# A change to a kernel

A Trainium2 kernel in raw Bass. Each change is traced through the code before it is run; then its result is given, and at the end why.

## The inputs

From the reference program:

~~~python
D_MODEL = 1024
BATCH = 1
SEQ = 256
DEPTH = 2
PLE_DIM = 256
N_HEADS = 16
HEAD_DIM = 64
ATT_DIM = N_HEADS * HEAD_DIM
NSA_KV_HEADS = 4
NSA_KV_DIM = NSA_KV_HEADS * HEAD_DIM
CMP_BLOCK = 32
CMP_STRIDE = 16
CMP_HIDDEN = 256
SEL_BLOCK = 64
SEL_TOPN = 16
WINDOW = 512
NSA_Q_BLOCK = 64
NSA_PROJ = ATT_DIM + 6 * NSA_KV_DIM + 3 * N_HEADS
MOBA_KV_HEADS = 4
MOBA_KV_DIM = MOBA_KV_HEADS * HEAD_DIM
MOBA_BLOCK = 256
MOBA_TOPK = 3
MOBA_Q_BLOCK = 16
N_GROUPS = 4
EXPERTS_PER_GROUP = 8
N_EXPERTS = N_GROUPS * EXPERTS_PER_GROUP
TOPK_IN_GROUP = 2
D_EXPERT = 128
NORM_EPS = 1e-6
FORCED_SCORE = 1e9
DEPTH_2 = 4
N_MIXERS = 3
N_SUB = 3
D_FF = 2816
MACARON_W = 0.5
N_A = (DEPTH_2 + 2) // 3
N_B = (DEPTH_2 + 1) // 3
N_C = DEPTH_2 // 3
N_A_VRES = max(N_A - 1, 0)
RW_HEAD = 64
RW_HEADS = D_MODEL // RW_HEAD
RW_DECAY_LORA = max(32, int(round(1.8 * D_MODEL ** 0.5 / 32)) * 32)
RW_AAA_LORA = max(32, int(round(1.8 * D_MODEL ** 0.5 / 32)) * 32)
RW_GN_EPS = 64e-5
MB_GROUPS = 8
def setup_inputs(seed=0):
    out = dict(first_inputs(seed))
    for name, value in second_inputs(seed + 1).items():
        if name != "x":
            out[name + "_2"] = value
    return out
def setup_inputs(seed=0):
    import zlib
    import numpy as np
    out = dict(_drawn_inputs(seed))
    spreads = {}
    factors = {'a_ck_pos': 3.877,
     'k_norm_shared': 2.956,
     'b_q_norm': 2.739,
     'moe_b_expert': 2.916,
     'rw_w1_2': 8.0,
     'rw_w2_2': 8.0,
     'rw_a0_2': 8.0,
     'rw_k_k_2': 4.356,
     'rw_k_a_2': 4.149,
     'rw_ln_w_2': 7.653,
     'rw_ln_b_2': 8.0,
     'rw_v0_2': 8.0,
     'rw_v1_2': 3.424,
     'rw_v2_2': 3.397,
     'mb_conv_b_2': 8.0,
     'mb_D_2': 5.038,
     'mb_norm_g_2': 5.744,
     'sw_q_norm_2': 8.0,
     'sw_k_norm_2': 8.0,
     'sw_sinks_2': 200.0}
    for name, (base, spread) in spreads.items():
        noise = np.random.default_rng([zlib.crc32(name.encode()), seed]).standard_normal(out[name].shape)
        drawn = base * np.exp(spread * noise) if base else spread * noise
        out[name] = jnp.asarray(drawn.astype(out[name].dtype))
    for name, factor in factors.items():
        out[name] = (out[name] * factor).astype(out[name].dtype)
    return out
~~~

## The kernel

This version passes the check below. Parts that the changes do not touch are left out, as marked.

~~~python
# ... lines 1 to 4 stand in the diff
from concourse.alu_op_type import AluOpType as ALU
F32 = mybir.dt.float32
FR = mybir.dt.float32r
I32 = mybir.dt.int32
ACT = mybir.ActivationFunctionType
AX = mybir.AxisListType
T = 256
D = 1024
KD = 8
SLOT = 3072
NSLOT = 4
PIECE = 1024
NPIECE = 8
# ... lines 18 to 24 left out
    cols, at = {}, 0
# ... lines 26 to 81 left out
        at = self.cols
# ... lines 83 to 86 left out
        at = self.size
# ... lines 88 to 92 left out
        for at, rows, cols, fn in self.params:
# ... lines 94 to 97 left out
        for at, rows, cols, fn in self.chunks:
# ... lines 99 to 148 left out
        self.sem, self.count, self.value, self.counted = sem, 0, {}, False
    def up(self, *events, by=1):
        self.count += by
        for event in events:
            self.value[event] = self.count
        return self.sem, by
# ... lines 155 to 160 left out
    def then_inc(self, sem, by):
        return self
# ... lines 163 to 165 left out
    def wait_ge(self, sem, value):
        if self.real is not None and value > self.seen.get(sem.name, 0):
            self.real.wait_ge(sem, value)
            self.seen[sem.name] = value
# ... lines 170 to 214 left out
        self.at, self.off, self.rows, self.cols, self.dst, self.freed = at, off, rows, cols, dst, []
class Piece:
    def __init__(self, at, raw, hi, lo, chunk, by, old, after):
        self.at, self.raw, self.hi, self.lo, self.chunk = at, raw, hi, lo, chunk
        self.by, self.old, self.after = by, old, after
# ... lines 220 to 226 left out
        self.ms, self.pieces, self.due = ms, pieces, due
class Lin:
    def __init__(self, st, name, kt, groups):
        self.st, self.name, self.kt, self.groups = st, name, kt, groups
# ... lines 231 to 233 left out
class Stage:
    pass
def build_program(nc, stop=None):
# ... lines 237 to 241 left out
    def sb(name, cols, dt=F32, rows=128):
        return ctx.enter_context(nc.sbuf_tensor(name, [rows, cols], dt))
    signals = []
    def signal(name):
        signals.append(Signal(ctx.enter_context(nc.semaphore(name))))
        return signals[-1]
    product, scored, turned, summed, small = (signal(n) for n in ("product", "scored", "turned", "summed", "small"))
    w_hi, x_hi, a_out, a_step = (signal(n) for n in ("w_hi", "x_hi", "a_out", "a_step"))
    w_lo_v, x_lo, v_out, x_new, v_ada, v_step = (
        signal(n) for n in ("w_lo_v", "x_lo", "v_out", "x_new", "v_ada", "v_step"))
    w_lo_g, g_step = signal("w_lo_g"), signal("g_step")
# ... lines 253 to 273 left out
    with ExitStack() as other:
        def sc(name, cols, dt):
            return other.enter_context(nc.sbuf_tensor(name, [128, cols], dt))
# ... lines 277 to 280 left out
        hx = sc("hx", 4096, FR)
    with ExitStack() as other:
        other.enter_context(nc.sbuf_tensor("below_hz", [128, 4096], F32))
# ... lines 284 to 298 left out
    in_hx = lambda k: (Hh[:, k, :], Hl[:, k, :])
# ... lines 300 to 332 left out
        at = len(chunks)
# ... lines 334 to 342 left out
    def piece(raw, c, slot, by, after):
        at = npieces[0]
        npieces[0] += 1
        n = 1
        for d in raw.shape[1:]:
            n *= d
        hi, lo = (wp[:, (2 * slot + j) * PIECE:(2 * slot + j) * PIECE + n] for j in range(2))
        if len(raw.shape) == 3:
            hi, lo = (a.rearrange("p (k n) -> p k n", k=raw.shape[1]) for a in (hi, lo))
        p = Piece(at, raw, hi, lo, c, by, slot_user.get(slot), after)
        slot_user[slot] = p
        c.freed += [({"v": w_lo_v, "g": w_lo_g}[who], ("piece", at)) for who in by]
        return p
    class Weights:
# ... lines 357 to 363 left out
        def one(self, raw, c):
            slot = self.slots[self.n % len(self.slots)]
            self.n += 1
            by = "g" if self.lead and self.n % 2 else "vg" if self.share else "v"
            return piece(raw, c, slot, by, self.after), slot
        def pieces(self, specs):
# ... lines 370 to 397 left out
        def take(self, n):
            early = []
            if len(self.ahead) < n:
                early = self.more(max(n, len(self.slots)) - len(self.ahead))
# ... lines 402 to 404 left out
        def lin(self, name):
            N, K, _ = self.specs[self.si]
            self.si += 1
            parts, groups, done = max(1, K // 1024), [], 0
            while done < N // 128:
                got, early = self.take(parts)
# ... lines 411 to 415 left out
        def tokens(self):
            got, early = self.take(self.specs[self.si][1] // 512)
# ... lines 418 to 420 left out
    def split_hi(e, pieces):
        for p in pieces:
            if p.after is not None:
                e.wait_ge(*p.after[0][p.after[1]])
            if p.old is not None:
                e.wait_ge(*product["used", p.old.at])
            e.wait_ge(*landed(p.chunk))
            e.act(p.hi, p.raw, ACT.Copy).then_inc(*w_hi.up(("piece", p.at)))
    def split_lo_v(e, pieces):
        for p in pieces:
            if "v" in p.by:
                e.wait_ge(*w_hi["piece", p.at])
                e.tt(p.share(p.lo, "v"), p.share(p.raw, "v"), p.share(p.hi, "v"), ALU.subtract).then_inc(
                    *w_lo_v.up(("piece", p.at)))
    def split_lo_g(e, pieces):
        for p in pieces:
            if "g" in p.by:
                e.wait_ge(*w_hi["piece", p.at])
                e.tt(p.share(p.lo, "g"), p.share(p.raw, "g"), p.share(p.hi, "g"), ALU.subtract).then_inc(
                    *w_lo_g.up(("piece", p.at)))
    def split_ready(e, p):
        e.wait_ge(*w_hi["piece", p.at])
        if "v" in p.by:
            e.wait_ge(*w_lo_v["piece", p.at])
        if "g" in p.by:
            e.wait_ge(*w_lo_g["piece", p.at])
    def mm3(e, out, w, x, start, stop):
        e.mm(out, w[0], x[0], start, False, skip=True)
        e.mm(out, w[0], x[1], False, False, skip=True)
        return e.mm(out, w[1], x[0], False, stop, skip=True)
    def lin_pe(e, lin, x, ready, freed, behind=lambda m: None):
        for g in lin.groups:
            for n, m in enumerate(g.ms):
# ... lines 454 to 456 left out
                for part, p in enumerate(g.pieces):
                    split_ready(e, p)
                    for k in range(kk):
                        c = part * kk + k
                        sig, event = ready(c)
# ... lines 462 to 468 left out
    def squares_dve(e, lin, dst, at=0):
# ... lines 470 to 474 left out
    def squares_act(e, lin, dst, sq3, at=0):
        for g in lin.groups:
            split_hi(e, g.due)
# ... lines 478 to 480 left out
    def only_split(split):
        def run(e, lin):
# ... lines 483 to 499 stand in the diff
                      ALU.add).then_inc(*x_new.up((lin.st, m), (lin.st, lin.name, m)))
# ... lines 501 to 511 left out
    def norm_act(e, st):
        for k in range(KD):
            e.wait_ge(*x_new[st - 1, k])
# ... lines 515 to 528 left out
        ps = bk.take(e, (st, "scale"), (v_out, (st, "scale")))
# ... lines 530 to 604 left out
    def ada_dve(e, i):
        w = ada[i][2].dst.rearrange("p (k n) -> p k n", k=8)
        acc = [ada_acc[:, n * 384:(n + 1) * 384] for n in range(2)]
        for k in range(2, 8):
            if k < 4:
                e.wait_ge(*a_step["ada", i, k % 2])
            else:
                e.wait_ge(*v_ada["part", i, k - 2])
            e.stt(acc[k % 2], w[:, k, :], cact[:, k:k + 1], acc[k % 2], ALU.mult, ALU.add).then_inc(
                *v_ada.up(("part", i, k), ("read", i)))
        e.wait_ge(*v_ada["part", i, 7])
        e.tt(acc[0], acc[0], acc[1], ALU.add).then_inc(*v_ada.up(("acc", i)))
    def ada_pe(e, i):
        ps = bk.take(e, ("ada", i), (v_ada, ("mods", i)))
# ... lines 619 to 621 left out
        ins.then_inc(*summed.up(("ada", i)))
    def ada_mods_dve(e, i):
        l, c, _ = ada[i]
# ... lines 625 to 644 stand in the diff
                fetch(("v", "vg", "g"))
            if u % 2 and pend is not None:
                g.summed[u], pend = pend, None
            if u >= first and u != first and u + 1 < units or first == u == 0:
                fetch(("v", "vg", "g"))
            if u % 2 == 0 and u >= first:
                pend = g.ada[u] = plan_ada()
            if first == u > 0:
                fetch(("v", "vg", "g"))
        assert len(g.pieces) == units
        return g
# ... lines 656 to 658 left out
    def part(halves, c):
        return [a[:, c:c + 128] for a in halves]
    def glu_pe(e, g, ready, hooks=(), cw=None):
        st = g.st
        bk.use([4, 5, 6, 7])
# ... lines 664 to 669 stand in the diff
                    for sig, event in ready(k):
                        e.wait_ge(*sig[event])
                    ins = mm3(e, ps[:, b * T:(b + 1) * T], part((p.hi, p.lo), k * 128), in_hx(k), k == 0, k == KD - 1)
                ins.then_inc(*product.up(("used", p.at), *([key] if b else [])))
        def spread(u):
# ... lines 675 to 677 left out
            e.mm(ps[:, 0:T], row_spread(u, 32), cw, True, True).then_inc(*summed.up(key))
        def down(u):
            p = g.pieces[u][2]
            split_ready(e, p)
            e.wait_ge(*x_lo[st, "hid", u])
# ... lines 683 to 704 left out
    def glu_act(e, g, hooks=(), cw=False):
        st = g.st
# ... lines 707 to 721 left out
        for u in range(g.units):
            if u < len(hooks):
# ... lines 724 to 729 stand in the diff
                for n in range(0 if u == g.first else u, u + 1):
                    hidden(n)
            if u == g.first > 0:
                split_hi(e, g.pieces[u + 1])
    def glu_dve(e, g, finish, hooks=(), cw=False):
        st = g.st
        def hidden(u):
            n = u % 3
            ps = bank(st, "glu", u)
            if cw:
# ... lines 740 to 748 left out
                e.wait_ge(*summed[st, "cw", u])
# ... lines 750 to 754 left out
            e.tt(el[n], sg[n], eh[n], ALU.subtract).then_inc(*x_lo.up((st, "hid", u)))
        for u in range(g.units):
            if u < len(hooks):
# ... lines 758 to 763 stand in the diff
                for n in range(0 if u == g.first else u, u + 1):
                    hidden(n)
            if u == g.first > 0:
                split_lo_v(e, g.pieces[u + 1])
            if u in g.summed:
                ada_mods_dve(e, g.summed[u])
        for m in range(8):
            e.wait_ge(*product[st, "down", g.units - 1, m | 1])
            finish(m, pb[m // 2][:, (m % 2) * T:(m % 2 + 1) * T])
# ... lines 773 to 778 stand in the diff
            sig, event = ready(k)
            e.wait_ge(*sig[event])
            ins = e.mm(ps[base:base + 16, 0:n], half_select(k), sq3[:, k, :], k == 0, k == count - 1)
        ins.then_inc(*summed.up((key, "sum")))
    def head_var_dve(e, key, base, n, mult, add, op1=ALU.add):
        e.wait_ge(*summed[key, "sum"])
        e.wait_ge(*v_step.last)
        ps = bank(key, "sum")[base:base + 16, 0:n]
# ... lines 787 to 790 left out
    def head_spread_pe(e, key, k, rows, base, n, root, freed):
        ps = bk.take(e, (key, "spread", k), freed)
        e.wait_ge(*v_step[root])
        e.mm(ps[:, 0:n], half_spread(k, base), rows, True, True).then_inc(*summed.up((key, "spread", k)))
# ... lines 795 to 798 left out
    class Unit:
        def __init__(self, h, q, k, bias, v, sink=None, gate=None, first=True, last=True, extra=(), q_key=None, k_key=None,
                     ready=()):
# ... lines 802 to 871 left out
    def attention_dve(e, st, units, off, bias_ready=None):
        for i in range(len(units) + 5):
# ... lines 874 to 906 left out
            if m is not None:
                e.wait_ge(*x_hi[st, "o", m])
                e.tt(Hl[:, m, :], bank(st, "o", m)[:, 0:T], Hh[:, m, :], ALU.subtract).then_inc(*x_lo.up((st, "o", m)))
    def alibi_pool(e, st, bias):
        e.wait_ge(*x_new[st - 1, 7])
        for h in range(16):
            e.ts(bias[h], C("dist"), -SLOPES[HEADS[h]], None, ALU.mult).then_inc(*g_step.up((st, "bias")))
    def copied_act(e, lin, dst):
        for g in lin.groups:
            split_hi(e, g.due)
# ... lines 917 to 929 stand in the diff
        dup = lambda a: (lambda I, n0, n1: dup_heads(W(a, a + 256)(I))[:, n0:n1])
        cut = lambda a: (lambda I, n0, n1: W(a + n0, a + n1)(I))
        w = Weights(st, (5, 6, 7), (x_new, (st - 1, 7)), (512, D, dup(1024)), (512, D, dup(1280)), (256, D, cut(1536)),
                    (256, D, cut(2048)), (D, D, lambda I, n0, n1: head_cols(W(0, 1024)(I))[:, n0:n1]))
# ... lines 934 to 946 left out
        l_out = w_out.lin("out")
# ... lines 948 to 961 left out
        units = []
        for h in range(16):
            g, r = HEADS[h] // 4, slice(64 * (h % 2), 64 * (h % 2) + 64)
            for b, (name, v_) in enumerate(vv):
                units.append(Unit(
# ... lines 967 to 971 left out
                    ready=[(a_out, (st, name, 1)), (v_out, (st, "pc", 1, 3))]))
# ... lines 973 to 1114 left out
        def act(e):
# ... lines 1116 to 1132 left out
            for qb in range(2):
                if qb == 0:
                    tokens_act(e, "vW", vW, 256, ACT.Copy)
                e.wait_ge(*v_step[st, "cdiff", qb])
# ... lines 1137 to 1154 stand in the diff
                        ahead=early, later=(x_lo, (st, "o", 7)))
        l_out = w_out.lin("out")
        qT, kT, vv = v3(wk, 0, 8, T), v3(wk, 2048, 2, T), v3(wk, 2560, 2, T)
        ksq = vv
        units = []
        for h in range(16):
            g, r = HEADS[h] // 4, slice(64 * (h % 2), 64 * (h % 2) + 64)
            units.append(Unit(h, qT[r, h // 2, :], kT[r, g // 2, :], bias(h),
                              lambda kb, g=g: vv[:, kb, g * 64:(g + 1) * 64], sink=sinks(h) if sinks else None,
                              q_key=((st, "q"), "unit", h // 2), k_key=((st, "k"), "unit", g // 2),
                              ready=[(a_out, (st, "v", 1))]))
# ... lines 1166 to 1199 left out
        def act(e):
            squares_act(e, l_k, kT, ksq)
            squares_act(e, l_q, qT, Q3)
            for tb in range(2):
                e.wait_ge(*product[st, "v", tb])
                if tb == 0:
                    e.wait_ge(*summed[(st, "k"), "sum"])
# ... lines 1207 to 1218 stand in the diff
        S = stage(st)
        offs = [3072, 3456] + [8192 + h * 384 for h in range(14)]
        bias = [wk[:, o:o + 384] for o in offs]
        A = grouped(st, (6, 7), lambda I: np.asarray(I["w_kv_shared"]), lambda I: np.asarray(I["b_w_q"])[0], in_hx, "kv",
                    in_hz, "q", 8192 + 14 * 384, lambda I: np.asarray(I["b_w_out"])[0], (7, 6, 5, 4, 3, 2), 1,
                    ("b_q", "k_shared"), lambda h: bias[h], None, (st, "bias"))
        def pe(e):
# ... lines 1226 to 1232 stand in the diff
            scaled_dve(e, st, "q", Zl, lambda k: pc("ln_mix1", k))
# ... lines 1234 to 1246 stand in the diff
    def swa(st, l):
        S = stage(st)
        W = lambda a, b: (lambda I: np.asarray(I["sw_w_qkv_2"])[0][:, a:b])
        A = grouped(st, range(3, 8), W(1024, 1536), W(0, 1024), in_hx, "h", in_hx, "h", 3072,
                    lambda I: np.asarray(I["sw_w_o_2"])[0], range(3, 8), 3, ("sw_q", "sw_k"), lambda h: C("swa"),
                    lambda h: pc("sinks", h), None)
        def pe(e):
# ... lines 1254 to 1260 stand in the diff
            adaln_dve(e, st, l, 1, True)
# ... lines 1262 to 1282 stand in the diff
            o += n
# ... lines 1284 to 1298 left out
        ready = lambda k: [(x_lo, (st, "h", k))]
# ... lines 1300 to 1371 left out
        def dve(e):
# ... lines 1373 to 1377 left out
            def norm_and_logits():
# ... lines 1379 to 1384 left out
                e.wait_ge(*summed[st, "lg"])
# ... lines 1386 to 1396 left out
            def finish(m, ps):
# ... lines 1398 to 1408 stand in the diff
                split_hi(e, G_.pieces[2])
                for name, a in (("ge", ge), ("e2", e2)):
                    e.wait_ge(*v_step[st, name])
# ... lines 1412 to 1431 stand in the diff
        def dve(e):
            adaln_gains_dve(e, st, l, s)
            norm_sums_dve(e, st)
            norm_dve(e, st)
            adaln_dve(e, st, l, s, True)
            e.ts(gs[:, 8:16], mods[:, l * 72 + s * 24 + 16:l * 72 + s * 24 + 24], 0.5, None, ALU.mult).then_inc(
                *v_step.up((st, "half")))
            def finish(m, ps):
                e.wait_ge(*v_step[st, "half"])
                e.stt(X3[:, m, :], ps, gs[:, 8 + m:9 + m], X3[:, m, :], ALU.mult, ALU.add).then_inc(*x_new.up((st, m)))
# ... lines 1442 to 1460 stand in the diff
            lin_pe(e, l_gate, in_hx, lambda c: (x_lo, (st, "h", c)), a_out)
# ... lines 1462 to 1474 stand in the diff
                    e.tt(Q3[:, m, :], Q3[:, m, :], bank(st, "proj", m)[:, 0:T], ALU.mult).then_inc(
                        *v_out.up((st, "proj", m)))
# ... lines 1477 to 1483 stand in the diff
            for g in l_gate.groups:
                split_hi(e, g.due)
# ... lines 1486 to 1506 stand in the diff
                        later=(summed, (st, "squares")))
        l_out = w_out.lin("out")
# ... lines 1509 to 1518 left out
        dst = lambda c: xsT[:, c, :] if c < 16 else (BT if c < 24 else CT)[:, c % 8, :]
        yh, yl = (lambda m: (Hh, Zh)[m // 8][:, m % 8, :]), (lambda m: (Hl, Zl)[m // 8][:, m % 8, :])
        ready = lambda c: (x_lo, (st, "h", c))
# ... lines 1522 to 1572 left out
        def pe(e):
# ... lines 1574 to 1595 left out
            for h in range(34):
# ... lines 1597 to 1618 left out
                for m in ([(h - 5) // 2] if h >= 5 and h % 2 else []) + ([15] if h == 33 else []):
# ... lines 1620 to 1623 left out
                    if m == 15:
                        ins.then_inc(*summed.up((st, "squares")))
            bk.use(range(8))
            for g in range(8):
                ps = bk.take(e, (st, "root", g), (v_out, (st, "root", g)))
                e.wait_ge(*v_step[st, "group root"])
                e.mm(ps[:, 0:T], row_spread(g, 8), hr[0:8, :], True, True).then_inc(*summed.up((st, "root", g)))
            lin_pe(e, l_out, lambda m: (yh(m), yl(m)), low_ready, x_new)
# ... lines 1632 to 1638 stand in the diff
            adaln_dve(e, st, l, 1, True)
# ... lines 1640 to 1698 left out
            def low(m):
                if m % 2 == 0:
                    e.wait_ge(*x_hi[st, "o", m])
                    e.tt(yl(m), xsT[:, m, :], yh(m), ALU.subtract).then_inc(*x_lo.up((st, "o", m)))
            for g in range(8):
                e.wait_ge(*summed[st, "root", g])
# ... lines 1705 to 1710 left out
            gated_dve(e, l_out, l)
        def act(e):
# ... lines 1713 to 1719 stand in the diff
            def silu(c):
                e.wait_ge(*v_step[st, "conv", c])
                e.act(dst(c), acc[c % 3], ACT.Silu).then_inc(*a_step.up((st, "silu", c)))
            for g in l_conv.groups:
                split_hi(e, g.due)
# ... lines 1725 to 1741 left out
            for h in range(34):
# ... lines 1743 to 1745 left out
                if h >= 2 and h % 2:
                    m = (h - 2) // 2
                    e.wait_ge(*g_step[st, "y", m])
                    e.act(zT[:, m, :], xsT[:, m, :], ACT.Square).then_inc(*a_step.up((st, "y2", m)))
            e.wait_ge(*summed[st, "squares"])
# ... lines 1751 to 1759 stand in the diff
            for m in range(16):
                e.wait_ge(*v_out[st, "y", m])
                e.wait_ge(*a_out[st, "z", m])
                e.tt(xsT[:, m, :], xsT[:, m, :], zT[:, m, :], ALU.mult).then_inc(*g_step.up((st, "y", m)))
# ... lines 1764 to 1770 stand in the diff
        KAPPA = float(np.exp(-0.5))
        offs = {n: i * 2048 for i, n in enumerate(("r", "k", "v", "kk", "a", "lw", "c"))}
        fl = {n: wk[:, a:a + 2048] for n, a in offs.items()}
        r3, k3, v3_, kk3, a3, lw3, c3 = (v3(wk, offs[n], 8, T) for n in ("r", "k", "v", "kk", "a", "lw", "c"))
        lo = v3(wk, 14336, 2, T)
# ... lines 1776 to 1778 left out
        ksq, xg = v3(wk, 19392, 8, T), v3(wk, 21440, 8, T)
# ... lines 1780 to 1788 stand in the diff
            return np.concatenate([ktiles(I_(f"rw_{n}1_2", i)(I)) for n, i in ranks], 1)
# ... lines 1790 to 1803 left out
        l_out = w_out.lin("out")
# ... lines 1805 to 1834 left out
        def pe(e):
# ... lines 1836 to 1840 left out
            def lora_in(name, at, rank, src, ready):
                w3 = first_of(at, rank)
                for n, a in enumerate(range(0, rank, 128)):
# ... lines 1844 to 1846 left out
                    for k in range(8):
                        sig, event = ready(k)
# ... lines 1849 to 1905 left out
        def split_mix_act(e, m, hi):
            for k in range(9):
                if k < 8:
                    e.wait_ge(*v_step[st, "mix", m, k])
                    if m == 3:
                        e.wait_ge(*product[st, "r", 7])
# ... lines 1912 to 1918 stand in the diff
            adaln_dve(e, st, l, 1, False)
# ... lines 1920 to 1974 left out
            e.wait_ge(*g_step[st, "tile", 7])
# ... lines 1976 to 1979 left out
            for k in range(9):
                if k < 8:
                    e.wait_ge(*summed[(st, "y"), "spread", k])
                    e.wait_ge(*g_step[st, "yg", k])
                    e.stt(y3[:, k, :], y3[:, k, :], pc(f"ln_w{j}", k), bank((st, "y"), "spread", k)[:, 0:T], ALU.mult,
                          ALU.mult).then_inc(*v_out.up((st, "yn", k)))
                if k:
                    e.wait_ge(*x_hi[st, "o", k - 1])
                    e.tt(Hl[:, k - 1, :], y3[:, k - 1, :], Hh[:, k - 1, :], ALU.subtract).then_inc(
# ... lines 1989 to 1995 stand in the diff
                pass
            for lin, dst, mix in ((l_r, r3, split_mix_act(e, 2, Ah)), (l_k, k3, split_mix_act(e, 3, Hh))):
                for g in lin.groups:
                    split_hi(e, g.due)
# ... lines 2000 to 2026 left out
            for m in range(8):
# ... lines 2028 to 2031 left out
                if m >= 2:
                    e.wait_ge(*v_step[st, "tile", m - 2])
                    e.wait_ge(*g_step[st, "tile", m - 2])
                e.act(e2, c3[:, m, :], ACT.Exp, scale=-KAPPA).then_inc(*a_step.up((st, "e2", m)))
                e.act(e3, c3[:, m, :], ACT.Exp, scale=KAPPA).then_inc(*a_step.up((st, "e3", m)))
                e.wait_ge(*g_step[st, "cut", m])
                e.act(e1, lw3[:, m, :], ACT.Exp, scale=-KAPPA).then_inc(*a_step.up((st, "e1", m)))
            e.wait_ge(*g_step[st, "tile", 7])
            e.wait_ge(*v_step[st, "tile", 7])
            interleaved(lambda m, n, mem: pair_act(e, m, n, mem))
            split_hi(e, w_out.first)
# ... lines 2043 to 2051 stand in the diff
            due_lo_g(e, l_r)
            due_lo_g(e, l_k)
            due_lo_g(e, l_v)
            if j:
                for m in range(8):
                    e.wait_ge(*v_step[st, "diff", m])
                    e.tt(v3_[:, m, :], v3_[:, m, :], diff3[:, m, :], ALU.add).then_inc(*g_step.up((st, "v", m)))
            for k in range(8):
                e3 = ex3[k % 2][:, 2, :]
                e.wait_ge(*v_step[st, "cum", k])
                e.tt(lw3[:, k, :], c3[:, k, :], lw3[:, k, :], ALU.subtract).then_inc(*g_step.up((st, "cut", k)))
# ... lines 2063 to 2066 left out
                e.tt(k3[:, k, :], k3[:, k, :], e3, ALU.mult).then_inc(*g_step.up((st, "tile", k)))
            interleaved(lambda m, n, mem: pair_pool(e, m, n, mem))
            split_lo_g(e, w_out.first)
            for k in range(8):
# ... lines 2071 to 2077 stand in the diff
            fm = lambda x3: (lambda u: x3[64 * uns[u][0]:64 * uns[u][0] + 64, m, uns[u][1] * 128:(uns[u][1] + 1) * 128])
            at_, bt_, kt_, rt_ = fm(kk3), fm(a3), fm(k3), fm(r3)
# ... lines 2080 to 2337 left out
        def pair_pool(e, m, n, mem):
# ... lines 2339 to 2342 left out
            e.tt(v3_[:, m, :], v3_[:, m, :], gate3[:, m, :], ALU.mult).then_inc(*g_step.up((st, "yb", m)))
            e.wait_ge(*a_step[st, "y2", m])
# ... lines 2345 to 2367 stand in the diff
    d_w = nc.dram_tensor("weights", [L.size], F32, kind="ExternalInput").ap()
    d_o = nc.dram_tensor("xT_out", [128, 2048], F32, kind="ExternalOutput").ap()
    def tensor_program(e):
        e.wait_ge(s_in, 48)
        for s in stages:
# ... lines 2373 to 2412 left out
        s.counted, s.count = True, 0
# ... lines 2414 to 2443 left out
~~~

## The check

Each version is built for the chip and then run in the instruction-level simulator with its race detector on. The run must end, and the outputs must be finite and agree with the reference within bounds. A version can fail by a data race, a semaphore race, a deadlock, NaN or inf, wrong values, a read of memory that it has not written, or a refusal by the build. The simulator fills memory that was never written with NaN and refuses most reads of bytes that still belong to an earlier tile.

## Change 1, to the kernel above

~~~diff
--- before.py
+++ after.py
@@ -1,4 +1,5 @@
 from contextlib import ExitStack
+import itertools
 import numpy as np
 import concourse.bass as bass
 import concourse.mybir as mybir
@@ -483,17 +484,23 @@
             for g in lin.groups:
                 split(e, g.due)
         return run
+    def last_hi(e, lin):
+        due_hi(e, lin)
+        split_hi(e, early(lin.st + 1))
+    def last_lo_g(e, lin):
+        due_lo_g(e, lin)
+        split_lo_g(e, early(lin.st + 1))
     due_hi, due_lo_v, due_lo_g = only_split(split_hi), only_split(split_lo_v), only_split(split_lo_g)
     def residual_dve(e, lin):
         for g in lin.groups:
-            split_lo_v(e, g.due)
+            split_lo_v(e, g.due if g is not lin.groups[-1] else early(lin.st + 1))
             for m in g.ms:
                 e.wait_ge(*product[lin.st, lin.name, m])
                 e.tt(X3[:, m, :], X3[:, m, :], bank(lin.st, lin.name, m)[:, 0:T], ALU.add).then_inc(
                     *x_new.up((lin.st, m), (lin.st, lin.name, m)))
     def gated_dve(e, lin, l):
         for g in lin.groups:
-            split_lo_v(e, g.due)
+            split_lo_v(e, g.due if g is not lin.groups[-1] else early(lin.st + 1))
             for m in g.ms:
                 e.wait_ge(*product[lin.st, lin.name, m])
                 e.stt(X3[:, m, :], bank(lin.st, lin.name, m)[:, 0:T], mod(l, 1, 2, m), X3[:, m, :], ALU.mult,
@@ -625,20 +632,26 @@
         e.wait_ge(*summed["ada", i])
         e.tt(mods[:, l * 72 + c * 3:l * 72 + c * 3 + 3], bank("ada", i)[:, 0:3], pc(f"ada_b{l}", c * 3, 3),
              ALU.add).then_inc(*v_ada.up(("mods", i)))
-    units_seen = [0]
-    def plan_glu(st, units, first, unit):
+    stages = []
+    def early(st):
+        return stages[st].first if st < len(stages) else []
+    def stage(st):
+        s = Stage()
+        s.st = st
+        assert st == len(stages)
+        stages.append(s)
+        return s
+    def plan_glu(st, units, first, unit, slot0, after):
         g = Stage()
         g.st, g.units, g.first, g.pieces, g.ada, g.summed = st, units, first, [], {}, {}
+        slot = itertools.count(slot0)
         def fetch(bys):
             u = len(g.pieces)
             c = chunk(128, 3072, lambda I: unit(I, u))
             g.pieces.append([])
             for j, by in enumerate(bys):
-                n = units_seen[0]
-                units_seen[0] += 1
-                g.pieces[u].append(piece(c.dst[:, j * PIECE:(j + 1) * PIECE], c, n % NPIECE, by,
-                                         (x_new, (st - 1, 7))))
-        fetch(("g", "g", "g"))
+                g.pieces[u].append(piece(c.dst[:, j * PIECE:(j + 1) * PIECE], c, next(slot) % NPIECE, by, after))
+        fetch(("v", "vg", "g"))
         pend = None
         for u in range(units):
             if u < first:
@@ -664,6 +677,18 @@
         def products(u):
             key = (st, "glu", u)
             ps = bk.take(e, key, (v_out, key))
+            if u == 0:
+                pair = g.pieces[u][0:2]
+                for p in pair:
+                    split_ready(e, p)
+                for k in range(KD):
+                    for sig, event in ready(k):
+                        e.wait_ge(*sig[event])
+                    for b, p in enumerate(pair):
+                        ins = mm3(e, ps[:, b * T:(b + 1) * T], part((p.hi, p.lo), k * 128), in_hx(k), k == 0 == b,
+                                  k == KD - 1)
+                ins.then_inc(*product.up(("used", pair[0].at), ("used", pair[1].at), key))
+                return
             for b, p in enumerate(g.pieces[u][0:2]):
                 split_ready(e, p)
                 for k in range(KD):
@@ -724,6 +749,8 @@
                 hooks[u]()
             elif u + 1 < g.units and u != g.first or g.first == 0 == u:
                 split_hi(e, g.pieces[u + 1])
+            elif u + 1 == g.units:
+                split_hi(e, early(st + 1))
             if g.ada.get(u) is not None:
                 ada_act(e, g.ada[u], st)
             if u >= g.first:
@@ -758,6 +785,8 @@
                 hooks[u]()
             elif u + 1 < g.units and u != g.first or g.first == 0 == u:
                 split_lo_v(e, g.pieces[u + 1])
+            elif u + 1 == g.units:
+                split_lo_v(e, early(st + 1))
             if g.ada.get(u) is not None:
                 ada_dve(e, g.ada[u])
             if u >= g.first:
@@ -773,6 +802,7 @@
     def glu_pool(e, g):
         for u in range(1, g.units):
             split_lo_g(e, g.pieces[u])
+        split_lo_g(e, early(g.st + 1))
     def head_sums_pe(e, key, base, sq3, n, count, ready):
         ps = bk.take(e, (key, "sum"), (v_step, (key, "sum")))
         for k in range(count):
@@ -917,13 +947,6 @@
             for m in g.ms:
                 e.wait_ge(*product[lin.st, lin.name, m])
                 e.act(dst[:, m, :], bank(lin.st, lin.name, m)[:, 0:T], ACT.Copy).then_inc(*a_out.up((lin.st, lin.name, m)))
-    stages = []
-    def stage(st):
-        s = Stage()
-        s.st = st
-        assert st == len(stages)
-        stages.append(s)
-        return s
     def nsa(st):
         S = stage(st)
         W = lambda a, b: (lambda I: np.asarray(I["a_w_in"])[0][:, a:b])
@@ -1137,18 +1160,18 @@
                 e.act(cs, cs, ACT.Exp).then_inc(*a_step.up((st, "cexp", qb)))
             attention_act(e, st, units, a_off)
             split_hi(e, w_out.first)
-            due_hi(e, l_out)
+            last_hi(e, l_out)
         def pool(e):
             split_lo_g(e, w.first)
             alibi_pool(e, st, bias)
             for l in list(l_win.values()) + l_k + [l_q]:
                 due_lo_g(e, l)
             split_lo_g(e, w_out.first)
-            due_lo_g(e, l_out)
+            last_lo_g(e, l_out)
         S.pe, S.dve, S.act, S.pool = pe, dve, act, pool
     def grouped(st, slots_in, w_kv, w_q, x_kv, t_kv, x_q, t_q, a_off, w_o, slots_out, early, gains, bias, sinks, bias_ready):
         A = Stage()
-        w = Weights(st, slots_in, (x_new, (st - 1, 7)), (256, D, lambda I, n0, n1: w_kv(I)[:, n0:n1]),
+        w = Weights(st, slots_in, None, (256, D, lambda I, n0, n1: w_kv(I)[:, n0:n1]),
                     (D, D, lambda I, n0, n1: head_cols(w_q(I))[:, n0:n1]), (None, D, lambda I: w_kv(I)[:, 256:512]))
         l_k, l_q, p_v = w.lin("k"), w.lin("q"), w.tokens()
         w_out = Weights(st, slots_out, (x_new, (st - 1, 7)), (D, D, lambda I, n0, n1: head_rows_of(w_o(I))[:, n0:n1]),
@@ -1207,12 +1230,13 @@
                 e.act(vv[:, tb, :], bank(st, "v", tb)[:, 0:256], ACT.Copy).then_inc(*a_out.up((st, "v", tb)))
             split_hi(e, w_out.first)
             attention_act(e, st, units, a_off)
-            due_hi(e, l_out)
+            last_hi(e, l_out)
         def pool(e):
             due_lo_g(e, l_k)
             due_lo_g(e, l_q)
             split_lo_g(e, w_out.first)
-            due_lo_g(e, l_out)
+            last_lo_g(e, l_out)
+        stages[st].first = w.first
         A.w, A.l_out, A.pe, A.dve, A.act, A.pool = w, l_out, pe, dve, act, pool
         return A
     def moba(st):
@@ -1226,7 +1250,6 @@
             norm_pe(e, st)
             A.pe(e)
         def dve(e):
-            split_lo_v(e, A.w.first)
             norm_sums_dve(e, st)
             norm_dve(e, st)
             scaled_dve(e, st, "kv", Hl, lambda k: pc("kv_norm", k))
@@ -1234,13 +1257,11 @@
             A.dve(e)
             residual_dve(e, A.l_out)
         def act(e):
-            split_hi(e, A.w.first)
             norm_act(e, st)
             scaled_act(e, st, "kv", Hh)
             scaled_act(e, st, "q", Zh)
             A.act(e)
         def pool(e):
-            split_lo_g(e, A.w.first)
             alibi_pool(e, st, bias)
             A.pool(e)
         S.pe, S.dve, S.act, S.pool = pe, dve, act, pool
@@ -1254,7 +1275,6 @@
             norm_pe(e, st)
             A.pe(e)
         def dve(e):
-            split_lo_v(e, A.w.first)
             adaln_gains_dve(e, st, l, 1)
             norm_sums_dve(e, st)
             norm_dve(e, st)
@@ -1262,21 +1282,20 @@
             A.dve(e)
             gated_dve(e, A.l_out, l)
         def act(e):
-            split_hi(e, A.w.first)
             norm_act(e, st)
             adaln_act(e, st, l, 1, Hh)
             A.act(e)
         def pool(e):
-            split_lo_g(e, A.w.first)
             A.pool(e)
         S.pe, S.dve, S.act, S.pool = pe, dve, act, pool
-    def moe(st, l):
+    def moe(st, l, slot0, after):
         S = stage(st)
         def unit(I, u):
             a = ktiles(np.asarray(I["moe_w_gate"])[l, u])
             b = ktiles(np.asarray(I["moe_w_up"])[l, u])
             return np.concatenate([a, b, np.asarray(I["moe_w_down"])[l, u]], 1)
-        G_ = plan_glu(st, 32, 2, unit)
+        G_ = plan_glu(st, 32, 2, unit, slot0, after)
+        S.first = G_.pieces[0]
         o = 0
         def take(n):
             nonlocal o
@@ -1398,11 +1417,9 @@
                 e.tt(X3[:, m, :], X3[:, m, :], ps, ALU.add).then_inc(*x_new.up((st, m)))
             glu_dve(e, G_, finish, (norm_and_logits, logits_by_token, weights_by_expert), True)
         def act(e):
-            split_hi(e, G_.pieces[0][0:2])
             for k in range(KD):
-                e.wait_ge(*x_new[st - 1, k])
+                e.wait_ge(*x_new[st - 1, 7])
                 e.act(Hh[:, k, :], X3[:, k, :], ACT.Copy, scale=gain(k)).then_inc(*x_hi.up((st, "h", k)))
-            split_hi(e, G_.pieces[0][2:3])
             def norm_and_logits():
                 split_hi(e, G_.pieces[1])
             def logits_by_token():
@@ -1412,20 +1429,19 @@
                     e.act(a, a, ACT.Exp).then_inc(*a_step.up((st, name)))
             glu_act(e, G_, (norm_and_logits, logits_by_token, lambda: None), True)
         def pool(e):
-            split_lo_g(e, G_.pieces[0][0:2])
             for k in range(KD):
                 e.wait_ge(*x_new[st - 1, k])
                 e.tt(Q3[:, k, :], X3[:, k, :], X3[:, k, :], ALU.mult).then_inc(*g_step.up((st, "square", k)))
-            split_lo_g(e, G_.pieces[0][2:3])
             glu_pool(e, G_)
         S.pe, S.dve, S.act, S.pool = pe, dve, act, pool
-    def ffn(st, l, s, w):
+    def ffn(st, l, s, w, slot0, after=None):
         S = stage(st)
         def unit(I, u):
             wi, wo = np.asarray(I["ffn_w_in_2"])[l, w], np.asarray(I["ffn_w_out_2"])[l, w]
             return np.concatenate([ktiles(wi[:, u * 128:(u + 1) * 128]),
                                    ktiles(wi[:, 2816 + u * 128:2816 + (u + 1) * 128]), wo[u * 128:(u + 1) * 128]], 1)
-        G_ = plan_glu(st, 22, 0, unit)
+        G_ = plan_glu(st, 22, 0, unit, slot0, after)
+        S.first = G_.pieces[0]
         def pe(e):
             norm_pe(e, st)
             glu_pe(e, G_, lambda k: [(x_lo, (st, "h", k))])
@@ -1442,19 +1458,18 @@
             glu_dve(e, G_, finish)
         def act(e):
             norm_act(e, st)
-            split_hi(e, G_.pieces[0])
             adaln_act(e, st, l, s, Hh)
             glu_act(e, G_)
         def pool(e):
-            split_lo_g(e, G_.pieces[0])
             glu_pool(e, G_)
         S.pe, S.dve, S.act, S.pool = pe, dve, act, pool
     def ple(st, l):
         S = stage(st)
         pT = pc(f"p{l}", 0, 512)
         ph, pl = ex[:, 0:512], ex[:, 512:1024]
-        w = Weights(st, range(8), (x_new, (st - 1, 7)), (D, D, lambda I, n0, n1: np.asarray(I["ple_w_gate"])[l][:, n0:n1]),
+        w = Weights(st, range(8), None, (D, D, lambda I, n0, n1: np.asarray(I["ple_w_gate"])[l][:, n0:n1]),
                     (D, 256, lambda I, n0, n1: np.asarray(I["ple_w_proj"])[l][:, n0:n1]), ahead=4)
+        S.first = w.first
         l_gate, l_proj = w.lin("gate"), w.lin("proj")
         def pe(e):
             norm_pe(e, st)
@@ -1462,13 +1477,12 @@
             lin_pe(e, l_proj, lambda k: (ph[:, k * T:(k + 1) * T], pl[:, k * T:(k + 1) * T]),
                    lambda c: (g_step, (st, "p")), v_out)
         def dve(e):
-            split_lo_v(e, w.first)
             norm_sums_dve(e, st)
             norm_dve(e, st)
             scaled_dve(e, st, "h", Hl, lambda k: pc(f"ln_ple{l}", k))
             due_lo_v(e, l_gate)
             for g in l_proj.groups:
-                split_lo_v(e, g.due)
+                split_lo_v(e, g.due if g is not l_proj.groups[-1] else early(st + 1))
                 for m in g.ms:
                     e.wait_ge(*product[st, "proj", m])
                     e.wait_ge(*a_out[st, "gate", m])
@@ -1477,7 +1491,6 @@
                     e.wait_ge(*v_out[st, "proj", m])
                     e.tt(X3[:, m, :], X3[:, m, :], Q3[:, m, :], ALU.add).then_inc(*x_new.up((st, m)))
         def act(e):
-            split_hi(e, w.first)
             norm_act(e, st)
             scaled_act(e, st, "h", Hh)
             e.act(ph, pT, ACT.Copy).then_inc(*x_hi.up((st, "p")))
@@ -1486,21 +1499,21 @@
                 for m in g.ms:
                     e.wait_ge(*product[st, "gate", m])
                     e.act(Q3[:, m, :], bank(st, "gate", m)[:, 0:T], ACT.Sigmoid).then_inc(*a_out.up((st, "gate", m)))
-            due_hi(e, l_proj)
+            last_hi(e, l_proj)
         def pool(e):
-            split_lo_g(e, w.first)
             e.wait_ge(*x_hi[st, "p"])
             e.tt(pl, pT, ph, ALU.subtract).then_inc(*g_step.up((st, "p")))
             due_lo_g(e, l_gate)
-            due_lo_g(e, l_proj)
+            last_lo_g(e, l_proj)
         S.pe, S.dve, S.act, S.pool = pe, dve, act, pool
     def mamba(st, l):
         S = stage(st)
         W = lambda a, b: (lambda I: np.asarray(I["mb_w_in_2"])[0][:, a:b])
         c_dt = raw_chunk(128, 256, lambda I: ktiles(W(6144, 6176)(I)), (v_step, (st, "dt weights")))
-        w = Weights(st, [4, 5, 6, 7] * 8 + [4, 5] * 8, (x_new, (st - 1, 7)),
+        w = Weights(st, [4, 5, 6, 7] * 8 + [4, 5] * 8, None,
                     (4096, D, lambda I, n0, n1: W(2048 + n0, 2048 + n1)(I)), (2048, D, lambda I, n0, n1: W(n0, n1)(I)),
                     ahead=3, share=True)
+        S.first = w.first
         l_conv, l_z = w.lin("conv"), w.lin("z")
         w_out = Weights(st, (4, 5, 6, 7), (x_new, (st - 1, 7)),
                         (D, 2048, lambda I, n0, n1: np.asarray(I["mb_w_out_2"])[0][:, n0:n1]), ahead=2,
@@ -1632,7 +1645,6 @@
         def dve(e):
             e.wait_ge(*x_hi[st, "dt weights"])
             e.tt(w_dt[1], c_dt.dst, w_dt[0], ALU.subtract).then_inc(*v_step.up((st, "dt weights")))
-            split_lo_v(e, w.first)
             adaln_gains_dve(e, st, l, 1)
             norm_sums_dve(e, st)
             norm_dve(e, st)
@@ -1713,7 +1725,6 @@
             e.wait_ge(*x_new[st - 1, 7])
             e.wait_ge(*landed(c_dt))
             e.act(w_dt[0], c_dt.dst, ACT.Copy).then_inc(*x_hi.up((st, "dt weights")))
-            split_hi(e, w.first)
             norm_act(e, st)
             adaln_act(e, st, l, 1, Hh)
             steps = softplus_act(e)
@@ -1751,9 +1762,8 @@
             for m in range(16):
                 e.wait_ge(*v_out[st, "yn", m])
                 e.act(yh(m), xsT[:, m, :], ACT.Copy).then_inc(*x_hi.up((st, "o", m)))
-            due_hi(e, l_out)
+            last_hi(e, l_out)
         def pool(e):
-            split_lo_g(e, w.first)
             due_lo_g(e, l_conv)
             due_lo_g(e, l_z)
             split_lo_g(e, w_out.first)
@@ -1764,7 +1774,7 @@
             for m in range(1, 16, 2):
                 e.wait_ge(*x_hi[st, "o", m])
                 e.tt(yl(m), xsT[:, m, :], yh(m), ALU.subtract).then_inc(*g_step.up((st, "o", m)))
-            due_lo_g(e, l_out)
+            last_lo_g(e, l_out)
         S.pe, S.dve, S.act, S.pool = pe, dve, act, pool
     def rwkv(st, l, j):
         S = stage(st)
@@ -1780,9 +1790,10 @@
         ex3 = [v3(wk, spare + i * 768, 3, T) for i in range(2)]
         kn = bsum[:, :]
         I_ = lambda name, n=j: (lambda I: np.asarray(I[name])[n])
-        w = Weights(st, [6, 7, 0, 1] * 2 + [6, 7, 1, 6, 7, 1, 6, 7] + [6, 7] * 4, (x_new, (st - 1, 7)),
+        w = Weights(st, [6, 7, 0, 1] * 2 + [6, 7, 1, 6, 7, 1, 6, 7] + [6, 7] * 4, None,
                     *[(D, D, lambda I, n0, n1, n=n: np.asarray(I["rw_w_rkv_2"])[j, n][:, n0:n1]) for n in range(3)],
                     ahead=3, share=True)
+        S.first = w.first
         l_r, l_k, l_v = w.lin("r"), w.lin("k"), w.lin("v")
         ranks = [("w", j), ("a", j), ("g", j)] + ([("v", 0)] if j else [])
         def first(I):
@@ -1912,7 +1923,6 @@
                     e.act(hi[:, k, :], Q3[:, k, :], ACT.Copy).then_inc(*x_hi.up((st, "mix", m, k)))
                 yield
         def dve(e):
-            split_lo_v(e, w.first)
             adaln_gains_dve(e, st, l, 1)
             norm_sums_dve(e, st)
             norm_dve(e, st)
@@ -1989,7 +1999,6 @@
                         *x_lo.up((st, "o", k - 1)))
             gated_dve(e, l_out, l)
         def act(e):
-            split_hi(e, w.first)
             norm_act(e, st)
             adaln_act(e, st, l, 1, H3)
             for _ in split_mix_act(e, 0, Hh):
@@ -2043,9 +2052,8 @@
             for k in range(8):
                 e.wait_ge(*g_step[st, "y", k])
                 e.act(Hh[:, k, :], y3[:, k, :], ACT.Copy).then_inc(*x_hi.up((st, "o", k)))
-            due_hi(e, l_out)
+            last_hi(e, l_out)
         def pool(e):
-            split_lo_g(e, w.first)
             for k in range(8):
                 e.wait_ge(*x_hi[st, "h", k])
                 e.tt(dx3[:, k, 1:T], H3[:, k, 0:T - 1], H3[:, k, 1:T], ALU.subtract).then_inc(*g_step.up((st, "dx", k)))
@@ -2071,7 +2079,7 @@
                 e.wait_ge(*v_out[st, "yn", k])
                 e.wait_ge(*g_step[st, "yb", k])
                 e.tt(y3[:, k, :], y3[:, k, :], v3_[:, k, :], ALU.add).then_inc(*g_step.up((st, "y", k)))
-            due_lo_g(e, l_out)
+            last_lo_g(e, l_out)
         def pair_pe(e, m, n, mem):
             mat = mem.mat
             of = lambda x: (lambda u: mat[x][:, u, :])
@@ -2345,23 +2353,23 @@
             e.tt(y3[:, m, :], y3[:, m, :], gate3[:, m, :], ALU.mult).then_inc(*g_step.up((st, "yg", m)))
         S.pe, S.dve, S.act, S.pool = pe, dve, act, pool
     nsa(0)
-    moe(1, 0)
+    moe(1, 0, 0, (x_lo, (0, "o", 7)))
     ple(2, 0)
     moba(3)
-    moe(4, 1)
+    moe(4, 1, 0, (x_lo, (3, "o", 7)))
     ple(5, 1)
-    ffn(6, 0, 0, 0)
+    ffn(6, 0, 0, 0, 3)
     rwkv(7, 0, 0)
-    ffn(8, 0, 2, 1)
-    ffn(9, 1, 0, 0)
+    ffn(8, 0, 2, 1, 0, (g_step, (7, "y", 7)))
+    ffn(9, 1, 0, 0, 2)
     mamba(10, 1)
-    ffn(11, 1, 2, 1)
-    ffn(12, 2, 0, 0)
+    ffn(11, 1, 2, 1, 3, (summed, (10, "squares")))
+    ffn(12, 2, 0, 0, 1)
     swa(13, 2)
-    ffn(14, 2, 2, 1)
-    ffn(15, 3, 0, 0)
+    ffn(14, 2, 2, 1, 1, (x_lo, (13, "o", 7)))
+    ffn(15, 3, 0, 0, 3)
     rwkv(16, 3, 1)
-    ffn(17, 3, 2, 1)
+    ffn(17, 3, 2, 1, 0, (g_step, (16, "y", 7)))
     d_x = nc.dram_tensor("xT_in", [128, 2048], F32, kind="ExternalInput").ap()
     d_p = nc.dram_tensor("params", [128, L.cols], F32, kind="ExternalInput").ap()
     d_c = nc.dram_tensor("consts", [128, NC], F32, kind="ExternalInput").ap()
~~~

### Trace

1. Hunks in order, no judgement.
- `import itertools`.
- `last_hi` and `last_lo_g` do the due pieces, then `early(lin.st + 1)`. `residual_dve` and `gated_dve` split `early(...)` in the last group instead of `g.due`. These touch wp slots, w_hi, w_lo_v and w_lo_g.
- `stages` and `stage` move up, and `early` is added. `plan_glu` takes `slot0` and `after`; unit 0 changes from ("g","g","g") to ("v","vg","g").
- `products(0)` interleaves gate and up over k in one PSUM bank.
- `glu_act`, `glu_dve` and `glu_pool` split `early(st + 1)` at the last unit.
- moba, swa, moe, ffn, ple, mamba and rwkv drop the splits of their first pieces at stage start. The `Weights` that follow a GLU or ple get `after=None`, and `S.first` is recorded.
- moe's ACT waits `x_new[st - 1, 7]` for every k.
- The calls carry explicit slots and waits.

2. Names. `grouped` has a parameter `early` (6 or 3, or tuple-like data), which could hide the function. Inside `grouped` only `last_hi(e, l_out)` and `last_lo_g(e, l_out)` are called. Both are defined in `build_program`, so they resolve the function there. ple uses `early(st + 1)` directly and has no such local. `due_hi` is assigned after `last_hi` but looked up at call time. `first` is set by moe, ffn, ple, mamba and rwkv, and by `stages[st].first = w.first` in grouped after `stage(st)`. Stage 0 is never asked for, and `early(18)` gives []. Closed.

3. `products(0)`. One bank holds 2·256 fp32 columns, 2 KiB. The start flag is `k == 0 == b`, true only for k=0, b=0. The first matmul clears the bits of the whole bank. At k=0, b=1 the first matmul has no start: does it add to stale data? The Trainium skill's PSUM page says `first_mm` clears bits over the whole bank in the quadrants written, and a matmul without it overwrites where the bit is clear. Columns 256..511 are therefore overwritten, then accumulated. No second start follows, so the b=0 sum survives the interleaving. The key and both `used` events go on the last matmul, and PE matmuls complete in order. Right.

4. Does dropping `g.due` for the last group on DVE lose a piece? ACT and Pool still walk every due list, so a nonempty last due would leave a lo unwritten. The refill lines are left out. What is printed: l_out is the only spec of the printed `w_out` in grouped and mamba, and l_proj is the last spec of ple's w. A refill beyond the final group has no spec left to draw on. With one piece ahead, group i brings piece i+1 and the last group none. No fault shows.

5. GLU to next stage. For ffn 8 with slot0 0, pieces 0..65 end in slot 65 % 8 = 1; ffn 9 starts at 2, the same ring continued. ffn 9 ends in 67 % 8 = 3, and mamba starts at 4. Both moes end in slot 7, and ple starts at 0. ffn 14 ends in 2, and ffn 15 starts at 3.
ffn 11 (slot0 3) ends in 4 but ffn 12 starts at 1. Slots 1, 2, 3 were last used by pieces 62, 63, 64: down of unit 20, gate and up of unit 21. At u=21 ACT waits `product["used", p.old.at]` for these before its own hidden(21). Can it deadlock? Unit 21's pieces were split at u=20. Products(21) needs a bank whose older unit DVE has evacuated. Down(20) needs x_lo "hid" 20, issued by DVE at u=20. None needs hidden(21). DVE, stalled at its early split, likewise owes nothing to these. The PE loop itself is left out, but products of 21 and down of 20 have no dependence on hidden(21). Closed.

6. Lin to GLU. DVE splits early before evacuating the last m. swa's w_out uses slots 3,4,5,6,7,3,4,5; ffn 14 takes 1, 2, 3, so slot 3 waits for the sixth piece, m=5, evacuated before m=7. moba's out slots are 7,6,5,4,3,2,7,6; moe takes 0, 1, 2, and slot 2 again waits for m=5. mamba uses 16 pieces over 4..7, so 4 and 5 belong to m=6; ffn 11 takes 3, 4, 5. ple's gate uses 0..7 and proj 0, 1; ffn 6 takes 3, 4, 5 and moba 6, 7, all gate pieces. No wait reaches an instruction behind the waiting engine.

7. Overlaid work memory. Are early hi writes safe against data of the stage still running? moe after nsa and moba, and ffn 14 after swa, carry x_lo (st,"o",7), the wait grouped's `w_out` already names in `later`. ffn 11 carries summed (10,"squares"), the wait of mamba's own `later`. ffn 8 and 17 carry g_step (st,"y",7), after Pool's last `y3 + v3_`. DVE still reads y3 there for `Hl[:, k - 1, :]`, behind x_hi "o". Does y3 lie in slots 0, 1 or 2? The line that places y3 and the wp overlay are left out. g_step (st,"y",7) by itself does not cover DVE's x_lo "o" reads of y3. This stays open as a risk, not a shown fault. The lo writes follow w_hi, so they inherit the waits.
With after=None the preceding stage is a GLU or ple that cycles all eight slots, so `p.old` covers the memory.

8. Chunks. mamba's `c_dt` is planned before w and freed only in stage 10, while w.first is now split in stage 9. With ahead=3, three 1024-column pieces are 3072 columns, one chunk. NSLOT is 4, so c_dt can stay resident. The chunks before it are ffn 9's last units and the ada chunks among them, freed by u=20. No cycle.

9. Waits that went with removed blocks. Each removed split made ACT wait x_new (st-1,7), and DVE and Pool inherited it through w_hi. moe's ACT writes Hh, still read by PE for later m of l_out; the new wait on `x_new[st - 1, 7]` stands before the first write. moe's Pool writes Q3[k] after x_new k; the printed Q3 uses in grouped are the query norm, earlier than l_out. `norm_act` waits x_new for every k, so the adaln or scaled writes of Hh after it come after all of l_out. After ple, Q3[:, k, :] is read by the instruction that raises x_new k, so a per-k overwrite is ordered. moba's `alibi_pool` waits x_new 7 itself. mamba's ACT keeps that wait too. rwkv's Pool starts at x_hi "h". ple's Pool waits x_hi "p" before writing pl. DVE's `adaln_gains_dve` came first in ffn already.

10. Unit 0's lo. moe and ffn formerly used Pool only; now DVE does "v" and its share of "vg" in `glu_dve`, `residual_dve`, `gated_dve` or ple's last proj group, and Pool in `last_lo_g` or `glu_pool`. `split_ready` waits both counters. Each counter is raised by one engine, in the order its program emits, so no semaphore race appears.

11. Forecast: no printed line gives a fault. The riskiest new access is ACT's early hi write into slots of the running stage; `e.wait_ge(*p.after[0][p.after[1]])` with `p.old` closes it wherever the layout is visible, and rwkv's y3 placement remains the residual doubt. A pass is expected, a data race being the next likeliest.

Verdict before the run: it passes the check (chance of passing: 76 in 100).

### Result

The version passed the check. It also gave the right result on a Trainium2 chip.

## Why change 1 passed

A near version failed with a data race:

~~~text
RaceCondition: Single-core race (core 0)
WRITE(hx) without proper synchronization with prior op READ(hx) which is PE instruction #1013, but this WRITE is only synchronized with PE instructions through #1010.
Prior Instruction I-3108 :  PE Matmult out=[dt.float32@pb3_set:[[512, 128], [1, 256]]] in=[dt.float32r@hx_set:[[4096, 128], [1, 256]], dt.float32r@wp_set+7168:[[16384, 128], [1, 128]]] start_tensor_calc=False stop_tensor_calc=False tile_size=(128, 128) tile_position=(0, 0) 
[cut]
~~~

From that version to this one:

~~~diff
--- before.py
+++ after.py
@@ -1419,5 +1419,5 @@
         def act(e):
             for k in range(KD):
-                e.wait_ge(*x_new[st - 1, k])
+                e.wait_ge(*x_new[st - 1, 7])
                 e.act(Hh[:, k, :], X3[:, k, :], ACT.Copy, scale=gain(k)).then_inc(*x_hi.up((st, "h", k)))
             def norm_and_logits():
~~~

The easiest place to break was moe's first write of `Hh`. `in_hx` gives `Hh` as the moving operand of matmuls, and every output m of the preceding l_out reads all its k tiles. `x_new[st - 1, k]` shows only that output k has been evacuated; PE may still be reading `Hh` tile 0 for a later m. Before the change, the removed `split_hi(e, G_.pieces[0][0:2])` made ACT wait `(x_new, (st - 1, 7))` first. The early pieces now carry `(x_lo, (st, "o", 7))`-type waits, so that cover is gone. `e.wait_ge(*x_new[st - 1, 7])`, standing before the first `Hh` write, restores it.

The near version differs only in that line, with index k. Its message names a WRITE of hx against a PE read of hx starting at its first column, with `wp_set+7168`: 7·1024, the lo half of slot 3, so likely the third matmul of an `mm3` at k = 0. The write was synchronised through PE instruction #1010, the read was #1013. The writer is not named, but is likely this ACT copy; which moe stage is not shown. The rule, that a buffer's last reader on another engine must be waited for before an engine overwrites it, comes from the message and the code.

The trace in hindsight. The forecast was right. Step 9 decided it: it saw that the removed splits took the `x_new` 7 wait away and that moe's new wait stands before the first `Hh` write. Step 11 ranked the early slot writes as riskiest, while the near run broke on `Hh`.

Step 2 is false in "(6 or 3, or tuple-like data)": the calls pass 1 for moba and 3 for swa; the shadowing conclusion stands.

Steps 4, 5, 6, 7 and 8 rest partly on left-out refills, PE loops, nsa and rwkv slots, the y3 and wp placement, and chunk residency. The pass settles their doubts for the simulator: no race on y3, no deadlock. The chip run shows a right result only.

To carry over. When weight splits are moved out of a stage's start, list the waits they gave the engine, and check that its next write to an operand buffer still waits for the last output of the previous linear, since output k's event does not cover PE reads for later outputs.
